# A change to a kernel

A Trainium2 kernel in raw Bass. Each change is traced through the code before it is run; then its result is given, and at the end why.

## The inputs

From the reference program:

~~~python
D_MODEL = 1024
BATCH = 1
SEQ = 512
DEPTH = 2
DEC_BATCH = 1
DEC_SEQ = 64
PAST_LEN = 512
CHUNK = 64
Q_BLOCK = 128
N_AB_LAYERS = (DEPTH + 1) // 2
N_MLA_LAYERS = DEPTH // 2
HEAD_DIM = 64
FOX_HEADS = 8
SB_HEADS = 8
FOX_W = FOX_HEADS * HEAD_DIM
SB_W = SB_HEADS * HEAD_DIM
AB_IN = 3 * FOX_W + FOX_HEADS + 3 * SB_W
AB_MIX = FOX_W + SB_W
FORGET_BIAS_INIT = 3.0
MLA_HEADS = 16
QK_NOPE = 64
QK_ROPE = 32
V_DIM = 64
Q_LORA = 384
KV_LORA = 256
MLA_DOWN = Q_LORA + KV_LORA + QK_ROPE
ROPE_BASE = 10000.0
N_GROUPS = 4
EXPERTS_PER_GROUP = 8
TOP_K_IN_GROUP = 2
EXPERT_HIDDEN = 256
DEEPNORM_ALPHA = (2 * DEPTH) ** 0.25
DEEPNORM_BETA = (8 * DEPTH) ** -0.25
LN_EPS = 1e-5
RMS_EPS = 1e-6
NEG_INF = -1e30
kernel_name = 'hybrid_fox_stickbreak_mla_hmoe_stream_step'
~~~

The reference program's inputs, by name, type and shape:

~~~text
x_prompt: float32 [1, 512, 1024]
x_sample: float32 [1, 64, 1024]
cache_fox_k: float32 [1, 1, 512, 8, 64]
cache_fox_v: float32 [1, 1, 512, 8, 64]
cache_fox_logf: float32 [1, 1, 512, 8]
cache_sb_k: float32 [1, 1, 512, 8, 64]
cache_sb_v: float32 [1, 1, 512, 8, 64]
cache_mla_ckv: float32 [1, 1, 512, 256]
cache_mla_krope: float32 [1, 1, 512, 32]
ab_w_in: float32 [1, 1024, 3080]
ab_b_forget: float32 [1, 8]
ab_w_out: float32 [1, 1024, 1024]
mla_w_down: float32 [1, 1024, 672]
mla_g_q: float32 [1, 384]
mla_g_kv: float32 [1, 256]
mla_w_uq: float32 [1, 384, 1536]
mla_w_ukv: float32 [1, 256, 2048]
mla_w_out: float32 [1, 1024, 1024]
moe_w_group: float32 [2, 1024, 4]
moe_b_group: float32 [2, 4]
moe_w_router: float32 [2, 4, 1024, 8]
moe_b_router: float32 [2, 4, 8]
moe_w_gate: float32 [2, 4, 8, 1024, 256]
moe_w_up: float32 [2, 4, 8, 1024, 256]
moe_w_down: float32 [2, 4, 8, 256, 1024]
ln_g: float32 [2, 2, 1024]
ln_b: float32 [2, 2, 1024]
~~~

## The kernel

This version passes the check below. Parts that the changes do not touch are left out, as marked.

~~~python
from contextlib import ExitStack
import concourse.bass as bass
from concourse import mybir
F32 = mybir.dt.float32
F32R = mybir.dt.float32r
I32 = mybir.dt.int32
U32 = mybir.dt.uint32
ALU = mybir.AluOpType
ACT = mybir.ActivationFunctionType
AX_X = mybir.AxisListType.X
P = 128
BANK = 512
D = 1024
J = D // P
SEQ, NEW, PAST = 512, 64, 512
T = SEQ + NEW
NT = 5
TP = NT * P
ROWS = [P, P, P, P, NEW]
KEYS = SEQ + PAST + NEW
NEW_AT = SEQ + PAST
VB = 9
KEY_RANGE = [(0, P), (0, 2 * P), (0, 3 * P), (0, 4 * P), (SEQ, KEYS)]
HD = 64
HEADS = 8
ROPE = 32
QW = HD + ROPE
Q_LORA, KV_LORA = 384, 256
JQ, JC = Q_LORA // P, KV_LORA // P
DOWN = Q_LORA + KV_LORA + ROPE
# ... lines 31 to 33 left out
CB = 64
# ... lines 35 to 47 left out
UNITS = 2 * NT
# ... lines 49 to 54 left out
def hold(eng, passed, *counts):
    for sem, count in counts:
        eng.wait_ge(sem, count)
    eng.sem_inc(passed, 1)
class Steps:
    def __init__(self, eng, sem, base=0, passed=None):
        self.eng, self.sem, self.base, self.n, self.passed = eng, sem, base, 0, passed
# ... lines 62 to 67 left out
class Core:
    def __init__(self, nc, ctx, dram):
# ... lines 70 to 76 left out
        self.k_past = dram["k_past"]
        self.v_past = dram["v_past"]
        self.w_out = dram["w_out"]
        self.w_latent_d = dram["w_latent"]
        self.w_rope_d = dram["w_rope"]
# ... lines 82 to 107 left out
        def sb(name, shape, dt=F32):
            return ctx.enter_context(nc.sbuf_tensor(name, shape, dt))
        self.psum = ctx.enter_context(nc.psum_tensor("psum", [P, 8, BANK], F32))
        self.passed = ctx.enter_context(nc.semaphore("passed"))
        self.w_out_in = [[ctx.enter_context(nc.semaphore(f"w_out_in{l}{h}")) for h in range(2)] for l in range(2)]
        self.gu_in = [[ctx.enter_context(nc.semaphore(f"gu_in{l}{n}")) for n in range(DEEP)] for l in range(2)]
        self.dn_in = [[ctx.enter_context(nc.semaphore(f"dn_in{l}{n}")) for n in range(DEEP)] for l in range(2)]
        self.g_in = [ctx.enter_context(nc.semaphore(f"g_in{l}")) for l in range(2)]
# ... lines 116 to 128 stand in the diff
        self.ones = sb("ones", [P, P])
        self.iota = sb("iota", [P, P])
        self.slot_id = sb("slot_id", [P, 2, NT])
# ... lines 132 to 141 left out
def r32(ap):
    return ap.bitcast(F32R)
def split_hi(nc, hi, a):
    return nc.scalar.activation(r32(hi), a, ACT.Copy)
def split_lo(nc, lo, a, hi):
    return nc.vector.tensor_tensor(r32(lo), a, hi, ALU.subtract)
def split_matmul(nc, dst, a, b, first, last):
    (ah, al), (bh, bl) = a, b
    nc.tensor.matmul(dst, r32(ah), r32(bh), start=first, stop=False)
    nc.tensor.matmul(dst, r32(ah), r32(bl), start=False, stop=False)
    return nc.tensor.matmul(dst, r32(al), r32(bh), start=False, stop=last)
def banks(k, first, count):
    return k.psum[:, first:first + count, :].rearrange("p b n -> p (b n)")
class Gates:
    def __init__(self, k):
# ... lines 157 to 164 left out
        at = 2 * T
# ... lines 166 to 180 left out
        self.z = banks(k, 0, 2)[0:HEADS, 0:T]
        self.trans = banks(k, 2, 1)
    def load(self, sp):
        k = self.k
# ... lines 185 to 193 stand in the diff
        k = self.k
        sp.wait_ge(self.cum_ready, 2)
        sp.dma_start(k.cum_d, self.cum).then_inc(self.out, 16)
        sp.wait_ge(self.tok_e, 4)
        sp.dma_start(k.o_logf_p.rearrange("a b (t p) h -> p (a b t) h", p=P), self.tok[:, 0:4, :]).then_inc(self.out, 16)
        sp.dma_start(k.o_logf_s.rearrange("a b t h -> (a b t) h"), self.tok[0:NEW, 4, :]).then_inc(self.out, 16)
        sp.wait_ge(self.out, 48)
    def fill(self, pool):
        k = self.k
        pool.memset(k.ident[:], 0.0).then_inc(self.filled, 1)
# ... lines 204 to 217 left out
        step(pool.affine_select(out=k.tri[:], in_=k.tri[:], compare_op=ALU.is_gt, fill=0.0, base=0, pattern=[[1, P]], channel_multiplier=-1))
        step(pool.memset(k.ones[:], 1.0))
        step(pool.iota(self.iota_i, [[1, P]], base=0, channel_multiplier=0))
# ... lines 221 to 224 left out
        step(pool.iota(self.id_i, [[T, 2], [P, NT]], base=1, channel_multiplier=1))
# ... lines 226 to 241 left out
        for n, src in enumerate((self.logf, self.cum)):
# ... lines 243 to 247 left out
    def split_x_hi(self, act):
        for j in range(J):
            if j % 2 == 0:
                act.wait_ge(self.xt_in[j // 2], 16)
            split_hi(self.nc, self.k.x_hi[:, j, :], self.k.xT[:, j, 0:T]).then_inc(self.x_hi_done, 1)
# ... lines 253 to 259 left out
    def split_x_lo(self, dve):
        for j in range(J):
            dve.wait_ge(self.x_hi_done, j + 1)
            split_lo(self.nc, self.k.x_lo[:, j, :], self.k.xT[:, j, 0:T], self.k.x_hi[:, j, :]).then_inc(self.x_lo_done, 1)
    def sums(self, dve):
# ... lines 265 to 270 left out
        v.tensor_tensor(logf[:, 0:SEQ], low[:, 0:SEQ], t_ln[:, 0:SEQ], ALU.subtract).then_inc(self.dve_step, 1)
# ... lines 272 to 274 left out
        v.tensor_tensor_scan(cum[:, 0:SEQ], ones[:, 0:SEQ], logf[:, 0:SEQ], 0.0, ALU.mult, ALU.add).then_inc(self.cum_ready, 1)
        v.tensor_tensor_scan(cum[:, SEQ:KEYS], ones[:, SEQ:KEYS], logf[:, SEQ:KEYS], 0.0, ALU.mult, ALU.add).then_inc(self.cum_ready, 1)
# ... lines 277 to 282 left out
            self.nc.vector.tensor_copy(dst[0:NEW, 4, :], self.trans[0:NEW, at + 4 * HEADS:at + 5 * HEADS]).then_inc(self.tok_e, 1)
def unit_of(u):
# ... lines 285 to 291 stand in the diff
    PAIRS, SB_PAIRS = 8, 4
    tag = "mla" if mla else "ab"
    with ExitStack() as c:
        sb = lambda n, s, d=F32: c.enter_context(nc.sbuf_tensor(f"{tag}_{n}", s, d))
# ... lines 296 to 302 left out
        if mla:
# ... lines 304 to 306 left out
            qh = [[sb(f"q{a}{h}", [QW, T]) for h in range(2)] for a in range(2)]
            kh = m["kh"]
        else:
            wp = k.wp
            w_hi = [sb(f"w_hi{a}", [P, J, P]) for a in range(2)]
# ... lines 312 to 320 stand in the diff
            rest = bias
            cumq = sb("cumq", [P, 2, NT])
            zeros = sb("zeros", [P, T])
        if mla:
# ... lines 325 to 336 stand in the diff
        def at_unit(a, u):
            h, t = u % 2, u // 2
            at = h * (EVEN + ODD) + (EVEN if t % 2 else 0)
            return a[:, at:at + WIDTH[t]]
        def room_free(sem, p, u):
            return (sem, UNITS * p + u - 3 if u >= 4 else UNITS * p)
        bank_t, bank_o = banks(k, 4, 1), banks(k, 5, 1)
        proj = banks(k, 6, 2)
        HT = T // 2
        halves = proj.rearrange("p (b n) -> p b n", b=2)[:, :, 0:HT]
        by_half = lambda a: a.rearrange("p (b n) -> p b n", b=2)
        def of_parity(each, p, par):
            return p * (each // 2) + (each - par * (each // 2))
# ... lines 350 to 364 left out
        with nc.Block() as block:
            @block.sync
            def _(sp):
                row = lambda a, at: a[bass.ds(at, 1), :, :].rearrange("a p n -> p (a n)")
                def load_w(p, n):
                    if mla:
                        hold(sp, passed, (s["projected"], STEPS * p))
                        sp.dma_start(wq[:], row(k.w_uq, p)).then_inc(s["w0_in"], 16)
                        sp.dma_start(wkv[:], row(k.w_ukv, p)).then_inc(s["w1_in"], 16)
                        return
                    hold(sp, passed, (s[f"lo{n}"], p))
# ... lines 376 to 383 stand in the diff
                        if fox_p >= 2:
                            hold(sp, passed, (s["bias_ready"], UNITS * (fox_p - 1)))
                        for h in range(2):
                            sp.dma_start(cumk[par][h], k.cum_d[bass.ds(2 * fox_p + h, 1), :].to_broadcast([P, KEYS])).then_inc(s[f"cumk_in{par}"], 16)
# ... lines 388 to 394 stand in the diff
                    sp.dma_start(o_p.rearrange("(t p) c -> p t c", p=P)[:, :, bass.ds(at * P, P)], full).then_inc(out, 16)
                    sp.dma_start(o_s[:, bass.ds(at * P, P)], new).then_inc(out, 16)
                def pair(p, par, kind, more):
                    if not more:
                        return
                    if mla:
                        if not (isinstance(p, int) and p + 2 >= PAIRS):
                            load_w(p + 2, 0)
                        return
# ... lines 404 to 414 stand in the diff
                    with sp.Fori(0, PAIRS // 2 - 1) as i:
                        pair(2 * i, 0, "mla", True)
                        pair(2 * i + 1, 1, "mla", True)
                    sp.wait_ge(m["latents_out"], 64)
# ... lines 419 to 429 stand in the diff
                            prefetch_w_out(k, sp, 0, (0,))
                    sp.wait_ge(s["probsT_ready"], UNITS * PAIRS)
                    prefetch_w_out(k, sp, 0, (1,))
                    sp.wait_ge(s["k_out"], 32 * PAIRS)
                    sp.wait_ge(s["v_out"], 32 * PAIRS)
            @block.tensor
            def _(pe):
                def banks_free(p, step, *more):
                    n = STEPS * p + step
                    hold(pe, passed, (s["proj_act"], n), (s["proj_dve"], n), *more)
# ... lines 440 to 459 stand in the diff
                        last.then_inc(s["projected"], 1)
                def project_mla(p, par, step):
                    order = list(MLA_AFTER).index(step)
# ... lines 463 to 486 left out
                    else:
                        for h in range(2):
                            for t in range(4):
                                last = turn(proj[0:QW, h * BANK + t * P:h * BANK + (t + 1) * P], h, t)
                    last.then_inc(s["projected"], 1)
                project, after = (project_mla, MLA_AFTER) if mla else (project_ab, AB_AFTER)
                def scores(p, par, u):
# ... lines 494 to 509 stand in the diff
                    n = UNITS * p + u
                    hold(pe, passed, (s["probs_ready"], n + 1) if kind == "sb" else (s["evened"], n + 1 - before_evened), (s["probsT_used"], n))
# ... lines 512 to 516 left out
                def values(p, par, t):
# ... lines 518 to 525 left out
                    last.then_inc(s["o_ready"], 1)
# ... lines 527 to 541 left out
                pe.wait_ge(s["zeroed"], n_zeroed)
                if not mla:
                    gates.products(pe)
                for step in after:
                    project(0, 0, step)
                    if step == "v1":
                        gates.turn(pe)
# ... lines 549 to 575 stand in the diff
                if not mla:
                    gates.split_x_hi(act)
                act.wait_ge(s["zeroed"], n_zeroed)
                copy = lambda dst, src, scale=1.0: nc.scalar.activation(dst, src, ACT.Copy, scale=scale)
                def copy_out(p, par, step):
                    n = STEPS * p + copied.index(step) + 1
                    waits = [(s["projected"], n)]
                    if step == "kt":
                        waits.append((s["k_out"], 32 * p))
                    if step == "vt":
                        waits.append((s["v_out"], 32 * p))
                    hold(act, passed, *waits)
                    if mla:
                        last = {
                            "q": lambda: copy(q_tok[:, 0:2, :, :].rearrange("p t h c -> p (t h c)"), proj[:, 0:4 * QW]),
                            "q4": lambda: copy(q_tok[0:NEW, 4, :, :].rearrange("p h c -> p (h c)"), proj[0:NEW, 0:2 * QW]),
                            "k": lambda: copy(kh[par][0][0:HD, 0:NEW_AT], proj[0:HD, :]),
                            "v": lambda: copy(v_all[par][:, 0:4, :].rearrange("p b c -> p (b c)"), proj[:, 0:BANK]),
                            "t4": lambda: copy(v_all[par][0:NEW, 8, :], proj[0:NEW, 0:P]),
# ... lines 595 to 613 stand in the diff
                    z = slot(u)[0:rows, 0:width]
                    hold(act, passed, (s["scores_ready"], n + 1), room_free(s["dve_step"], p, u))
                    nc.scalar.activation(at_unit(rest, u)[0:rows], z, ACT.Sigmoid, scale=-1.0).then_inc(s["soft_ready"], 1)
                    hold(act, passed, room_free(s["probsT_ready"], p, u))
                    nc.scalar.activation(at_unit(probs, u)[0:rows], z, ACT.Sigmoid).then_inc(s["scored"], 1)
                def exponent(p, u):
                    _, t, rows, _, width = unit_of(u)
# ... lines 621 to 633 left out
                def pair(p, par, kind, more):
# ... lines 635 to 644 left out
                    for u in range(UNITS):
                        turn_out(p, u)
# ... lines 647 to 652 stand in the diff
                    nc.scalar.preload_act_table(ACT.Sigmoid)
                first_copies(split, copy_out, gates_part)
                each_pair(act, pair)
            @block.vector
            def _(dve):
                v = nc.vector
                if mla:
# ... lines 660 to 668 stand in the diff
                v.memset(probsT[:, :, :, 4, :], 0.0).then_inc(s["zeroed"], 1)
                dve.wait_ge(s["zeroed"], n_zeroed)
                if not mla:
                    gates.split_x_lo(dve)
# ... lines 673 to 684 left out
                def copy_out(p, par, step):
                    n = STEPS * p + copied.index(step) + 1
                    waits = [(s["projected"], n)]
                    if step == "kt":
                        waits.append((s["k_out"], 32 * p))
                    if step == "vt":
                        waits.append((s["v_out"], 32 * p))
                    hold(dve, passed, *waits)
                    if mla:
# ... lines 694 to 699 left out
                        last = {
                            "q": lambda: v.tensor_copy(q_tok[:, 2:4, :, :].rearrange("p t h c -> p (t h c)"), proj[:, BANK:BANK + 4 * QW]),
                            "q4": q4,
                            "k": lambda: v.tensor_copy(kh[par][1][0:HD, 0:NEW_AT], proj[HD:P, :]),
                            "v": lambda: v.tensor_copy(v_all[par][:, 4:8, :].rearrange("p b c -> p (b c)"), proj[:, BANK:2 * BANK]),
                            "t4": t4,
# ... lines 706 to 717 stand in the diff
                        }[step]()
                    last.then_inc(s["proj_dve"], 1)
                    if step == "q4":
# ... lines 721 to 727 stand in the diff
                    hold(dve, passed, (s["scores_ready"], n + 1), *([(s["bias_ready"], n + 1 - UNITS * SB_PAIRS)] if kind == "fox" else []),
                         room_free(s["probs_ready"], p, u))
                    add = at_unit(bias, u)[0:rows] if kind == "fox" else m["mask"][0:rows, m["mask_width"][t] - width:m["mask_width"][t]]
                    v.tensor_tensor_reduce(out=at_unit(score, u)[0:rows], in0=slot(u)[0:rows, 0:width], in1=add,
                                           scale=-1.0 if kind == "fox" else -float(QW) ** -0.5, scalar=3e38, op0=ALU.add, op1=ALU.min,
                                           accum_out=small[0:rows, u % NT, 0:1]).then_inc(s["scored"], 1)
                def stick(p, u):
                    _, t, rows, _, width = unit_of(u)
# ... lines 736 to 743 left out
                    v.tensor_tensor(taken, taken, left[:, 1:width], ALU.mult).then_inc(s["probs_ready"], 1)
# ... lines 745 to 756 left out
                def pair(p, par, kind, more):
# ... lines 758 to 764 left out
                    else:
                        if kind == "fox":
# ... lines 767 to 771 left out
                            last.then_inc(s["cumq_ready"], 1)
# ... lines 773 to 777 left out
                    for u in range(UNITS):
# ... lines 779 to 781 left out
                        else:
                            if u + LEAD - 1 < UNITS:
                                logits(p, u + LEAD - 1, kind)
                            if u + 2 < UNITS:
                                even(p, u + 2)
# ... lines 787 to 792 stand in the diff
                if not mla:
                    gates.copy_turned(dve)
                each_pair(dve, pair)
            if not mla:
                @block.gpsimd
                def _(pool):
                    gates.fill(pool)
                    pool.wait_ge(s["zeroed"], n_zeroed)
                    fills = {x: pool.to_reg(x) for x in (NEG, 0.0, 1.0)}
                    def decay(p, par, u):
                        h, t, rows, lo, width = unit_of(u)
# ... lines 804 to 813 left out
                    def cut(p, u, room, src, fill, done):
                        _, t, rows, _, width = unit_of(u)
                        hold(pool, passed, (s[src], UNITS * p + u + 1))
                        d = at_unit(room, u)[0:rows, width - rows:width]
                        pool.affine_select(out=d, in_=d, compare_op=ALU.is_gt, fill=fills[fill], base=0, pattern=[[-1, rows]],
                                           channel_multiplier=1).then_inc(s[done], 1)
# ... lines 820 to 828 left out
def load_gate_up(k, sp, layer, expert, gu_in, parts):
    row, at = k.w_gate_up[layer, bass.ds(expert, 1)].rearrange("a p n -> p (a n)"), 0
    for part in parts:
        wide = part.shape[1] * 2 * EH
        sp.dma_start(part.rearrange("p j n -> p (j n)"), row[:, at:at + wide]).then_inc(gu_in, 16)
# ... lines 834 to 850 left out
class MixOut:
    def __init__(self, k, c, tag, layer, r):
        self.k, self.nc, self.layer, self.r = k, k.nc, layer, r
        sb = lambda n, s, d=F32: c.enter_context(k.nc.sbuf_tensor(f"{tag}_{n}", s, d))
# ... lines 855 to 858 left out
        self.w_hi, self.w_lo, self.mix_hi, self.mix_lo = room["w_hi"], room["w_lo"], room["mix_hi"], room["mix_lo"]
        small = room["small"][:, :, :].rearrange("p j n -> p (j n)")
        self.g, self.b = small[:, 0:D], small[:, D:2 * D]
        at = 2 * D
# ... lines 863 to 871 left out
        self.p_in, self.mixT_act, self.mixT_dve, self.y_ready, self.y_read, self.steps_s, self.var_done, self.inv_done, self.x_ready = (
            sem(n) for n in "p_in mixT_act mixT_dve y_ready y_read step var_done inv_done x_ready".split())
        self.xt_ready, self.xt_copied, self.logit_mm, self.logit_done, self.out_sem = (
            sem(n) for n in "xt_ready xt_copied logit_mm logit_done out".split())
        self.pad, self.blank, self.w_hi_done, self.w_lo_done = (sem(n) for n in "pad blank w_hi_done w_lo_done".split())
        self.gmax_done, self.gap_done, self.gexp_done, self.egap_done, self.hot_done, self.ranked, self.listed, self.lists_done, self.tokens_ready = (
            sem(n) for n in "gmax_done gap_done gexp_done egap_done hot_done ranked listed lists_done tokens_ready".split())
# ... lines 879 to 889 left out
        self.both = hidT.rearrange("p s j q -> p (s j q)")[:, 0:(NT + 1) * NE].rearrange("p (t e) -> p t e", t=NT + 1)
        at = 0
        def cut(width, dtype=F32):
# ... lines 893 to 901 left out
    def sync(self, sp):
        k, layer = self.k, self.layer
        if layer == 0:
            sp.dma_start(k.x[:, 0:4, :], k.x_rows[0:SEQ, :].rearrange("(t p) d -> p t d", p=P)).then_inc(self.p_in, 16)
            sp.dma_start(k.x[0:NEW, 4, :], k.x_rows[SEQ:T, :]).then_inc(self.p_in, 16)
        sp.dma_start(self.g, k.ln_g[layer, 0:1, :].to_broadcast([P, D])).then_inc(self.p_in, 16)
        sp.dma_start(self.b, k.ln_b[layer, 0:1, :].to_broadcast([P, D])).then_inc(self.p_in, 16)
# ... lines 909 to 920 left out
    def tensor(self, pe):
        k, nc = self.k, self.nc
        def out_proj(t, first, last):
# ... lines 924 to 928 left out
            for n in range(first, last):
# ... lines 930 to 933 left out
                done = split_matmul(nc, self.y(t)[0:ROWS[t], h * BANK:(h + 1) * BANK], (part(self.mix_hi), part(self.mix_lo)),
                                    (self.w_hi[h][:, j, :], self.w_lo[h][:, j, :]), j == 0, j == J - 1)
            if last == 2 * J:
                done.then_inc(self.y_ready, 1)
# ... lines 938 to 956 left out
        def ranks(n):
# ... lines 958 to 964 left out
            for d in range(1, b):
                lo = max(0, a - d)
# ... lines 967 to 991 left out
    def scalar(self, act):
        k, nc = self.k, self.nc
        def copy(t, width):
            act.wait_ge(self.xt_ready, t + 1)
            nc.scalar.activation(k.xT[:, 0:width, t * P:t * P + ROWS[t]],
                                 self.xtr[:, 0:width * P].rearrange("p (j q) -> p j q", q=P)[:, :, 0:ROWS[t]],
                                 ACT.Copy).then_inc(self.xt_copied, 1)
        def copy_mix(t):
            if t >= 2:
                act.wait_ge(self.y_ready, t - 1)
            split_hi(nc, self.mix_hi[:, t % 2, :, 0:ROWS[t]], self.mixT[:, :, t * P:t * P + ROWS[t]]).then_inc(self.mixT_act, 1)
        def store(t):
            act.wait_ge(self.x_ready, t + 1)
            act.dma_start(k.x_d[t * P:t * P + ROWS[t], :], k.x[0:ROWS[t], t, :]).then_inc(self.out_sem, 16)
        copy_mix(0)
        copy_mix(1)
        for h in range(2):
            act.wait_ge(k.w_out_in[self.layer][h], 16)
            for j in range(J):
                split_hi(nc, self.w_hi[h][:, j, :], self.w[h][:, j, :]).then_inc(self.w_hi_done, 1)
# ... lines 1012 to 1027 left out
    def vector(self, dve):
# ... lines 1029 to 1111 left out
        for h in range(2):
            for j in range(J):
                dve.wait_ge(self.w_hi_done, h * J + j + 1)
                split_lo(nc, self.w_lo[h][:, j, :], self.w[h][:, j, :], self.w_hi[h][:, j, :]).then_inc(self.w_lo_done, 1)
# ... lines 1116 to 1157 left out
        last = nc.vector.bn_stats(stats[0:r, t % 2, h, :], x[:, h * BANK:(h + 1) * BANK])
# ... lines 1159 to 1171 left out
class Extra:
    def __init__(self, k, c, tag, r, m):
        self.k, self.nc, self.r, self.m = k, k.nc, r, m
        sb = lambda n, s, d=F32: c.enter_context(k.nc.sbuf_tensor(f"{tag}_{n}", s, d))
# ... lines 1176 to 1223 left out
    def table(self, dve):
        k, v, steps, nx, r = self.k, self.nc.vector, self.m.steps, self.nx, self.r
        row = k.mix[CB:CB + 1, NT - 1, :]
        iota, xend = k.iota[CB:CB + 1, :], self.xend[CB:CB + 1, :]
        tab = row[:, 0:nx * NE].rearrange("p (n e) -> p n e", n=nx)
        at = nx * NE
        tab_f, at = row[:, at:at + NB_TAB], at + NB_TAB
        ended, at = row[:, at:at + nx // TRIP], at + nx // TRIP
# ... lines 1232 to 1266 left out
def mixture(k, tag, layer, r, combined):
    nc, passed = k.nc, k.passed
    with ExitStack() as c:
        lend_places(k, c, layer)
        sb = lambda n, s, d=F32: c.enter_context(nc.sbuf_tensor(f"{tag}_{n}", s, d))
# ... lines 1272 to 1291 left out
        xgT_ready, silu_ready, hid_ready, hid_turned, hidT_ready, y_act, y_dve, xi_done, yi_done = (
            sem(n) for n in "xgT_ready silu_ready hid_ready hid_turned hidT_ready y_act y_dve xi_done yi_done".split())
# ... lines 1294 to 1305 left out
        def done(sems, b, s, trip, ring):
            n, held = place(b, s, trip, ring)
            return sems[n], held
        def since(sem, count):
            return [(sem, count)] if not isinstance(count, int) or count > 0 else []
# ... lines 1311 to 1320 left out
    with ExitStack() as c:
        after = combined(c)
        with nc.Block() as block:
            @block.sync
            def _(sp):
# ... lines 1326 to 1349 left out
                sp.dma_start(r["g"], k.ln_g[layer, 1:2, :].to_broadcast([P, D])).then_inc(r["g_in"], 16)
                sp.dma_start(r["b"], k.ln_b[layer, 1:2, :].to_broadcast([P, D])).then_inc(r["g_in"], 16)
# ... lines 1352 to 1354 left out
            def _(pool):
                m.gpsimd(pool)
                def column(table, held, done, b, s):
                    if isinstance(b, int):
                        return table[:, b:b + 1]
                    pool.tensor_copy(held[s][:], table[:, bass.ds(b, 1)]).then_inc(done, 1)
                    return held[s][:, 0:1]
                def gather(b, s=0, trip=0, copied=None):
# ... lines 1363 to 1367 left out
                    pool.indirect_dma_start(out=xg[n], out_offset=None, in_=k.x_d[:, :],
                                            in_offset=bass.IndirectOffsetOnAxis(ap=idx, axis=0),
                                            bounds_check=T - 1, oob_is_err=False).then_inc(x_in[n], 16)
                def scatter(b, s=0, trip=0, copied=None):
# ... lines 1372 to 1376 left out
                    pool.indirect_dma_start(out=k.y_d[:, :], out_offset=bass.IndirectOffsetOnAxis(ap=idx, axis=0),
                                            in_=yo[n], in_offset=None, bounds_check=2 * T - 1, oob_is_err=False).then_inc(y_out[n], 16)
# ... lines 1379 to 1451 left out
                def last(b, s, trip):
                    turn_hid(b, s, trip)
                    down(b, s, trip)
# ... lines 1455 to 1457 left out
            def _(act):
# ... lines 1459 to 1463 left out
                def out(b, s, trip):
                    n, held = place(b, s, trip, YRING)
                    hold(act, passed, done(dn_used, b, s, trip, DEEP), *since(y_out[n], 16 * (held - 1)))
                    nc.scalar.activation(yo[n][:, 0:BANK], y(s)[0:CB, :], ACT.Copy).then_inc(y_act, 1)
# ... lines 1468 to 1478 left out
            def _(dve):
# ... lines 1480 to 1489 left out
                def out(b, s, trip):
                    n, held = place(b, s, trip, YRING)
                    hold(dve, passed, done(dn_used, b, s, trip, DEEP), *since(y_out[n], 16 * (held - 1)))
                    nc.vector.tensor_copy(yo[n][:, BANK:D], y(s)[CB:P, :]).then_inc(y_dve, 1)
# ... lines 1494 to 1518 left out
                def last(b, s, trip):
                    copy_h(b, s, trip)
                    out(b, s, trip)
                each_block(dve, step, copy_x, last)
                after["vector"](dve)
def combine(k, c, tag, r, m=None):
    nc = k.nc
    half = ROPE // 2
    sb = lambda n, s, d=F32: c.enter_context(nc.sbuf_tensor(f"{tag}_{n}", s, d))
# ... lines 1528 to 1532 left out
    steps_s, centre, centred, squares, inv, inv_step, x_ready, out_sem = (
        sem(n) for n in "step centre centred squares inv inv_step x_ready out".split())
# ... lines 1535 to 1547 left out
    def sync(sp):
        def load_y(t):
            for c_ in range(2):
                at = c_ * T + t * P
# ... lines 1552 to 1559 stand in the diff
            for t in range(NT):
                sp.wait_ge(x_ready, t + 1)
                dst = k.o_y_p[0, t * P:(t + 1) * P, :] if t < 4 else k.o_y_s[0, :, :]
# ... lines 1563 to 1571 left out
        sp.dma_start(m["ckvT"][:, :, SEQ:NEW_AT], k.ckv_past).then_inc(past_in, 16)
        for h in range(4):
            sp.dma_start(m["kh"][h // 2][h % 2][HD:QW, SEQ:NEW_AT], k.kr_past).then_inc(past_in, 16)
# ... lines 1575 to 1580 left out
    def vector(dve):
        v = nc.vector
        steps = Steps(dve, steps_s)
        def add(t):
# ... lines 1585 to 1590 left out
            v.tensor_scalar(sums[0:rows, t, 1:2], sums[0:rows, t, 0:1], -1.0 / D, None, ALU.mult).then_inc(centre, 1)
# ... lines 1592 to 1637 left out
                last = v.tensor_copy(m["kh"][h // 2][h % 2][HD:QW, at:at + rows], tr[0:ROPE, BANK + 2 * P:BANK + 2 * P + rows])
# ... lines 1639 to 1652 left out
    def gpsimd(pool):
        def inverse(t):
            rows = ROWS[t]
            pool.wait_ge(squares, t + 1)
            pool.tensor_scalar(sums[0:rows, t, 2:3], sums[0:rows, t, 2:3], 1.0 / D, LN_EPS, ALU.mult, ALU.add).then_inc(inv_step, 1)
# ... lines 1658 to 1669 left out
        pool.memset(m["mask"][0:HD, m["mask_width"][0] - HD:m["mask_width"][0]], NEG).then_inc(filled, 1)
# ... lines 1671 to 1720 left out
    def tensor(pe):
# ... lines 1722 to 1730 left out
        def down(t):
            pe.wait_ge(xt_act, t + 1)
            if t == 0:
                pe.wait_ge(k.w_latent_in, 32)
# ... lines 1735 to 1743 stand in the diff
            rows = ROWS[t]
            pe.wait_ge(normed, t + 1)
            if t:
# ... lines 1747 to 1752 left out
            nc.tensor.transpose(tr[0:ROPE, BANK + 2 * P:BANK + 2 * P + rows], kr[0:rows, t, :], k.ident[0:rows, 0:rows]).then_inc(turned, 1)
# ... lines 1754 to 1763 left out
    sb = lambda n, s, d=F32: k.ctx.enter_context(k.nc.sbuf_tensor(f"moe{layer}_{n}", s, d))
# ... lines 1765 to 1768 left out
def lend_places(k, c, layer):
    with ExitStack() as early:
        sb = lambda n, s: early.enter_context(k.nc.sbuf_tensor(f"mix{layer}_{n}", s, F32))
        w_hi, w_lo = [sb(f"w_hi{h}", [P, J, BANK]) for h in range(2)], [sb("w_lo0", [P, J, BANK])]
        k.mix_rooms = {"w_hi": w_hi, "w_lo": w_lo, "small": sb("small", [P, J - 2, 2 * EH])}
# ... lines 1774 to 1804 left out
    sb = lambda n, s, d=F32: c.enter_context(k.nc.sbuf_tensor(f"mla_{n}", s, d))
    m.update({"wq": sb("wq", [P, JQ, 2 * QW]), "wkv": sb("wkv", [P, JC, 2 * P]), "ckv": sb("ckv", [P, NT, KV_LORA]), "kr": sb("kr", [P, NT, ROPE]), "cqT": sb("cqT", [P, JQ, TP]), "ckvT": sb("ckvT", [P, JC, KEYS]),
                 "kh": [[sb(f"kh{a}{h}", [QW, KEYS]) for h in range(2)] for a in range(2)], "mask": sb("mask", [P, 704]),
# ... lines 1808 to 1867 left out
    rows = lambda n: dram[n].rearrange("a b t h d -> (a b t) (h d)")
# ... lines 1869 to 1873 left out
~~~

## The check

Each version is built for the chip and then run in the instruction-level simulator with its race detector on. The run must end, and the outputs must be finite and agree with the reference within bounds. A version can fail by a data race, a semaphore race, a deadlock, NaN or inf, wrong values, a read of memory that it has not written, or a refusal by the build. The simulator fills memory that was never written with NaN and refuses most reads of bytes that still belong to an earlier tile.

## Change 1, to the kernel above

~~~diff
--- before.py
+++ after.py
@@ -116,13 +116,13 @@
         self.signals = []
         self.sb = sb
         self.xT = sb("xT", [P, J, TP])
-        self.mix = sb("mix", [P, NT, D])
+        mix_room = sb("mix", [P, J * DOWN])
+        self.mix = mix_room[:, 0:NT * D].rearrange("p (t d) -> p t d", t=NT)
         self.ident = sb("ident", [P, P])
         self.cum_tok = sb("cum_tok", [P, NT, HEADS])
         self.half = sb("half", [P, 1])
         self.logits = sb("logits", [P, NT, GROUPS + NE])
-        self.w_latent = self.mix[:, :, :].rearrange("p t d -> p (t d)").rearrange("p (j n) -> p j n", j=J)
-        self.w_rope = sb("w_rope", [P, J, ROPE])
+        self.w_latent = mix_room[:].rearrange("p (j n) -> p j n", j=J)
         self.w_latent_in = ctx.enter_context(nc.semaphore("w_latent_in"))
         self.glog = sb("glog", [P, NT, 8])
         self.tri = sb("tri", [P, P])
@@ -185,9 +185,9 @@
         sp.dma_start(self.wf, k.w_f).then_inc(self.wf_in, 16)
         for b in range(4):
             sp.dma_start(k.xT[:, 2 * b:2 * b + 2, 0:T], k.x_t[:, 2 * b:2 * b + 2, :]).then_inc(self.xt_in[b], 16)
-        for n in range(3):
+        for n in AB_WEIGHTS:
             sp.dma_start(k.wp[n][:].rearrange("p j n -> p (j n)"), k.w_ab[n]).then_inc(k.wp_in[n], 16)
-            if n == 0:
+            if n == AB_WEIGHTS[0]:
                 sp.dma_start(self.bf, k.b_f).then_inc(self.f_in, 16)
                 sp.dma_start(self.logf[:, SEQ:NEW_AT], k.logf_past).then_inc(self.f_in, 16)
     def store(self, sp):
@@ -285,7 +285,10 @@
     h, t = u % 2, u // 2
     lo, hi = KEY_RANGE[t]
     return h, t, ROWS[t], lo, hi - lo
-AB_AFTER = {"q0": -1, "q1": 0, "k0": 2, "k1": 3, "kt": 4, "v0": 5, "v1": 7, "vt": 8}
+AB_AFTER = {"v0": -1, "v1": 0, "vt": 2, "q0": 3, "q1": 5, "k0": 6, "k1": 7, "kt": 8}
+AB_WEIGHTS = (2, 0, 1)
+AB_ROOM = (1, 0, 0)
+PAST_AT = T
 MLA_AFTER = {"q": -1, "q4": 0, "k": 2, "v": 4, "t4": 6, "t": 8}
 def attend(k, mla, m, gates=None):
     nc, passed = k.nc, k.passed
@@ -312,9 +315,11 @@
             w_lo = [sb(f"w_lo{a}", [P, J, P]) for a in range(2)]
             room = k.xT[:, :, :].rearrange("p j n -> p (j n)")
             cumk = [[room[:, (2 * a + h) * KEYS:(2 * a + h + 1) * KEYS] for h in range(2)] for a in range(2)]
-            qh = [[sb(f"q{a}{h}", [P, T]) for h in range(2)] for a in range(2)]
-            kT = [sb(f"kT{a}", [P, KEYS]) for a in range(2)]
-            kh = [[kT[a], kT[a]] for a in range(2)]
+            q_hi = [sb(f"q_hi{h}", [P, T]) for h in range(2)]
+            q_lo = [sb(f"q_lo{h}", [P, T]) for h in range(2)]
+            k_both = [sb(f"k_both{h}", [P, KEYS]) for h in range(2)]
+            k_past = sb("k_past", [P, PAST])
+            kT = sb("kT", [P, T])
             vT = sb("vT", [P, T])
             k_tok = sb("k_tok", [P, NT, P])
             bias = sb("bias", [P, ROOM])
@@ -325,12 +330,12 @@
             names = ("zeroed projected proj_act proj_dve scores_ready scored probs_ready probsT_ready "
                      "probsT_used o_ready o_done dve_step rot_step roped evened")
         else:
-            names = ("zeroed hi0 hi1 hi2 lo0 lo1 lo2 kp_in0 kp_in1 vp_in0 vp_in1 cumk_in0 cumk_in1 cumq_ready projected proj_act proj_dve k_out v_out "
+            names = ("zeroed hi0 hi1 hi2 lo0 lo1 lo2 kp_in kp_hi kp_lo q_hi_done k_hi_done vp_in0 vp_in1 cumk_in0 cumk_in1 cumq_ready projected proj_act proj_dve k_out v_out "
                      "scores_ready scored bias_ready bias_step probs_ready probsT_ready probsT_used o_ready o_done "
                      "dve_step soft_ready masked beta_cut evened")
         s = {n: sem(n) for n in names.split()}
         s.update({f"w{n}_in": w_in for n, w_in in enumerate(m["w_in"] if mla else k.wp_in)})
-        n_zeroed = 5 if mla else 8
+        n_zeroed = 5 if mla else 6
         STEPS = 6 if mla else 5
         before_evened = 0 if mla else UNITS * SB_PAIRS
         slot = lambda u: banks(k, SCORE_BANK[u], 2 if u // 2 == NT - 1 else 1)
@@ -376,8 +381,8 @@
                     sp.dma_start(wp[n][:].rearrange("p j n -> p (j n)"), row(k.w_ab, p * 3 + n)).then_inc(s[f"w{n}_in"], 16)
                 def load_past(p, par, fox):
                     if not isinstance(p, int) or p:
-                        hold(sp, passed, (s["o_ready"], NT * (p - 1)))
-                    sp.dma_start(kT[par][:, SEQ:NEW_AT], row(k.k_past, p)).then_inc(s[f"kp_in{par}"], 16)
+                        hold(sp, passed, (s["o_ready"], NT * (p - 1)), (s["kp_lo"], p))
+                    sp.dma_start(k_past[:], row(k.k_past, p)).then_inc(s["kp_in"], 16)
                     sp.dma_start(v_all[par][:, 4:8, :].rearrange("p b n -> p (b n)"), row(k.v_past, p)).then_inc(s[f"vp_in{par}"], 16)
                     if fox:
                         fox_p = p - SB_PAIRS
@@ -388,7 +393,7 @@
                 def store(p, par, kind, kv):
                     o_p, o_s = k.o_kv[kind][kv], k.o_kv[kind][kv + 2]
                     at = p - SB_PAIRS if kind == "fox" else p
-                    done = STEPS * p + (5 if kv else 3)
+                    done = STEPS * p + (2 if kv else 5)
                     hold(sp, passed, (s["proj_act"], done), (s["proj_dve"], done))
                     full, new = (v_all[par][:, 0:4, :], v_all[par][0:NEW, 8, :]) if kv else (k_tok[:, 0:4, :], k_tok[0:NEW, 4, :])
                     out = s["v_out"] if kv else s["k_out"]
@@ -404,11 +409,11 @@
                     last_w = isinstance(p, int) and p + 2 >= PAIRS
                     kind = "fox" if p + 1 >= SB_PAIRS else "sb"
                     load_past(p + 1, 1 - par, kind == "fox")
-                    for n in range(3):
+                    for n in AB_WEIGHTS:
                         if not last_w:
                             load_w(p + 2, n)
+                    store(p + 1, 1 - par, kind, 1)
                     store(p + 1, 1 - par, kind, 0)
-                    store(p + 1, 1 - par, kind, 1)
                 if mla:
                     load_w(1, 0)
                     prefetch_w_out(k, sp, 1, (0, 1))
@@ -419,11 +424,11 @@
                 else:
                     gates.load(sp)
                     load_past(0, 0, False)
-                    for n in range(3):
+                    for n in AB_WEIGHTS:
                         load_w(1, n)
+                    store(0, 0, "sb", 1)
+                    gates.store(sp)
                     store(0, 0, "sb", 0)
-                    gates.store(sp)
-                    store(0, 0, "sb", 1)
                     for p in range(PAIRS):
                         pair(p, p % 2, None, p + 1 < PAIRS)
                         if p == SB_PAIRS:
@@ -440,20 +445,19 @@
                 def project_ab(p, par, step):
                     n = "qkv".index(step[0])
                     if step[1] == "t":
-                        banks_free(p, 2 if n == 1 else 4)
+                        banks_free(p, 4 if n == 1 else 1)
+                        src = kT if n == 1 else vT
                         for t in range(NT):
-                            at = NEW_AT if (t == 4 and n == 1) else t * P
-                            src = kT[par] if n == 1 else vT
-                            last = nc.tensor.transpose(proj[0:ROWS[t], t * P:(t + 1) * P], src[:, at:at + ROWS[t]], k.ident[:])
+                            last = nc.tensor.transpose(proj[0:ROWS[t], t * P:(t + 1) * P], src[:, t * P:t * P + ROWS[t]], k.ident[:])
                         last.then_inc(s["projected"], 1)
                         return
                     half = int(step[1])
                     if half == 0:
-                        banks_free(p, (0, 1, 3)[n], (s[f"lo{n}"], p + 1))
+                        banks_free(p, (2, 3, 0)[n], (s[f"lo{n}"], p + 1))
                     for j in range(4 * half, 4 * half + 4):
                         for b in range(2):
                             at = slice(b * HT, (b + 1) * HT)
-                            last = split_matmul(nc, halves[:, b, :], (w_hi[(par + n) % 2][:, j, :], w_lo[(par + n) % 2][:, j, :]),
+                            last = split_matmul(nc, halves[:, b, :], (w_hi[(par + AB_ROOM[n]) % 2][:, j, :], w_lo[(par + AB_ROOM[n]) % 2][:, j, :]),
                                                 (k.x_hi[:, j, at], k.x_lo[:, j, at]),
                                                 j == 0, j == J - 1)
                     if half:
@@ -494,16 +498,22 @@
                     h, t, rows, lo, width = unit_of(u)
                     n = UNITS * p + u
                     if u == 0:
-                        hold(pe, passed, (s["proj_act"], STEPS * (p + 1)), (s["proj_dve"], STEPS * (p + 1)),
-                             *([] if mla else [(s[f"kp_in{par}"], of_parity(16, p, par))]))
+                        hold(pe, passed, (s["proj_act"], STEPS * (p + 1)), (s["proj_dve"], STEPS * (p + 1)))
                     elif u >= LEAD:
                         used = u - 3 + (u % 2) if u >= UNITS - 2 else u - 4
-                        hold(pe, passed, (s["scored"], n - u + used + 1))
-                    q = qh[par][h][0:QW, t * P:t * P + rows] if mla else qh[par][h][:, t * P:t * P + rows]
-                    key = kh[par][h][0:QW, lo:lo + width] if mla else kh[par][h][:, lo:lo + width]
-                    last = nc.tensor.matmul(slot(u)[0:rows, 0:min(width, BANK)], q, key[:, 0:min(width, BANK)], start=True, stop=True)
-                    if width > BANK:
-                        last = nc.tensor.matmul(slot(u)[0:rows, BANK:width], q, key[:, BANK:width], start=True, stop=True)
+                        hold(pe, passed, (s["scored"], n - u + used + 1), *([(s["kp_lo"], p + 1)] if u == UNITS - 2 and not mla else []))
+                    at_t = slice(t * P, t * P + rows)
+                    if mla:
+                        q, key = qh[par][h][0:QW, at_t], kh[par][h][0:QW, lo:lo + width]
+                        last = nc.tensor.matmul(slot(u)[0:rows, 0:min(width, BANK)], q, key[:, 0:min(width, BANK)], start=True, stop=True)
+                        if width > BANK:
+                            last = nc.tensor.matmul(slot(u)[0:rows, BANK:width], q, key[:, BANK:width], start=True, stop=True)
+                    else:
+                        pieces = [(0, width, 0)] if t < 4 else [(0, PAST, PAST_AT), (PAST, width, SEQ)]
+                        for q, first in ((q_hi[h], True), (q_lo[h], False)):
+                            for a, b, at in pieces:
+                                last = nc.tensor.matmul(slot(u)[0:rows, a:b], r32(q[:, at_t]), r32(k_both[h][:, at:at + b - a]),
+                                                        start=first, stop=not first)
                     last.then_inc(s["scores_ready"], 1)
                 def turn(p, u, kind):
                     _, t, rows, _, _ = unit_of(u)
@@ -549,27 +559,27 @@
                 if not mla:
                     pe.wait_ge(gates.tok_e, 4)
                 each_pair(pe, pair)
-            copied = list(MLA_AFTER) if mla else ["q1", "k1", "kt", "v1", "vt"]
+            copied = list(MLA_AFTER) if mla else ["v1", "vt", "q1", "k1", "kt"]
             after_of = MLA_AFTER if mla else AB_AFTER
             def splits(split, p, par, u):
                 if mla:
                     return
                 last = lambda ahead: isinstance(p, int) and p + ahead >= PAIRS
                 if u == 1 and not last(1):
-                    split(p + 1, 1 - par, 2)
-                if u == 4 and not last(2):
+                    split(p + 1, 1 - par, 1)
+                if u == 6 and not last(2):
+                    split(p + 2, par, 2)
+                if u == 8 and not last(2):
                     split(p + 2, par, 0)
-                if u == 8 and not last(2):
-                    split(p + 2, par, 1)
             def first_copies(split, copy_out, gates_part):
                 if not mla:
+                    split(0, 0, 2)
                     split(0, 0, 0)
-                    split(0, 0, 1)
                     gates_part()
                 for step in copied:
                     copy_out(0, 0, step)
                     if not mla:
-                        {"q1": lambda: split(0, 0, 2), "k1": lambda: split(1, 1, 0), "v1": lambda: split(1, 1, 1)}.get(step, lambda: None)()
+                        {"v1": lambda: split(0, 0, 1), "q1": lambda: split(1, 1, 2), "k1": lambda: split(1, 1, 0)}.get(step, lambda: None)()
             @block.scalar
             def _(act):
                 nc.scalar.preload_act_table_set("natural_log_exp_and_others")
@@ -595,19 +605,31 @@
                             "t": lambda: copy(qh[par][0][:, 0:SEQ], proj[0:QW, 0:BANK]),
                         }[step]()
                     else:
+                        def q1():
+                            copy(by_half(r32(q_hi[0][0:HD, :])), halves[0:HD], HD ** -0.5)
+                            copy(by_half(r32(q_hi[1][HD:P, :])), halves[HD:P], HD ** -0.5).then_inc(s["q_hi_done"], 1)
+                            copy(by_half(r32(q_hi[0][HD:P, :])), halves[0:HD], HD ** -0.5)
+                            return copy(by_half(r32(q_hi[1][0:HD, :])), halves[HD:P], HD ** -0.5)
+                        def k1():
+                            copy(by_half(r32(k_both[0][0:HD, 0:T])), halves[0:HD])
+                            copy(by_half(r32(k_both[1][HD:P, 0:T])), halves[HD:P]).then_inc(s["k_hi_done"], 1)
+                            return copy(by_half(kT[:]), halves)
                         last = {
-                            "q1": lambda: copy(by_half(qh[par][0][0:HD, :]), halves[0:HD], HD ** -0.5),
-                            "k1": lambda: copy(kT[par][:, 0:HT], halves[:, 0, :]),
+                            "q1": q1, "k1": k1,
                             "kt": lambda: copy(k_tok[:, 0:4, :].rearrange("p t c -> p (t c)"), proj[:, 0:BANK]),
                             "v1": lambda: copy(vT[:, 0:HT], halves[:, 0, :]),
                             "vt": lambda: copy(v_all[par][:, 0:4, :].rearrange("p t c -> p (t c)"), proj[:, 0:BANK]),
                         }[step]()
                     last.then_inc(s["proj_act"], 1)
                 def split(p, par, n):
-                    used = STEPS * (p - 1) + (2, 4)[n] if n < 2 else STEPS * p + 1
-                    waits = [] if isinstance(p, int) and p == 0 and n < 2 else [(s["projected"], used)]
+                    used = STEPS * p + 1 if n == 1 else STEPS * (p - 1) + (4, 0, 3)[n]
+                    waits = [] if isinstance(p, int) and p == 0 and n != 1 else [(s["projected"], used)]
                     hold(act, passed, (s[f"w{n}_in"], 16 * (p + 1)), *waits)
-                    split_hi(nc, w_hi[(par + n) % 2][:], wp[n][:]).then_inc(s[f"hi{n}"], 1)
+                    split_hi(nc, w_hi[(par + AB_ROOM[n]) % 2][:], wp[n][:]).then_inc(s[f"hi{n}"], 1)
+                def split_past(p):
+                    hold(act, passed, (s["kp_in"], 16 * (p + 1)), (s["scores_ready"], UNITS * p))
+                    copy(r32(k_both[0][0:HD, PAST_AT:]), k_past[0:HD, :])
+                    copy(r32(k_both[1][HD:P, PAST_AT:]), k_past[HD:P, :]).then_inc(s["kp_hi"], 1)
                 def shares(p, u):
                     _, t, rows, _, width = unit_of(u)
                     n = UNITS * p + u
@@ -647,6 +669,8 @@
                         if u + LEAD - 1 < UNITS:
                             ahead(p, u + LEAD - 1)
                         copies(u)
+                        if u == 0 and not mla:
+                            split_past(p)
                         splits(split, p, par, u)
                 def gates_part():
                     gates.logs(act)
@@ -660,9 +684,8 @@
                     v.memset(q_tok[NEW:P, 4, :, :], 0.0).then_inc(s["zeroed"], 1)
                     v.memset(small[:], 0.0).then_inc(s["zeroed"], 1)
                 else:
-                    for a in range(2):
-                        v.memset(qh[a][0][HD:P, :], 0.0).then_inc(s["zeroed"], 1)
-                        v.memset(qh[a][1][0:HD, :], 0.0).then_inc(s["zeroed"], 1)
+                    v.memset(q_lo[0][HD:P, :], 0.0).then_inc(s["zeroed"], 1)
+                    v.memset(q_lo[1][0:HD, :], 0.0).then_inc(s["zeroed"], 1)
                     v.memset(zeros[:], 0.0).then_inc(s["zeroed"], 1)
                 for a in range(2):
                     v.memset(v_all[a][NEW:P, 8, :], 0.0).then_inc(s["zeroed"], 1)
@@ -706,12 +729,16 @@
                             "t": lambda: v.tensor_copy(qh[par][1][:, 0:SEQ], proj[0:QW, BANK:2 * BANK]),
                         }[step]()
                     else:
+                        def q1():
+                            hold(dve, passed, (s["q_hi_done"], p + 1))
+                            v.scalar_tensor_tensor(by_half(r32(q_lo[0][0:HD, :])), halves[0:HD], HD ** -0.5, by_half(q_hi[0][0:HD, :]), ALU.mult, ALU.subtract)
+                            return v.scalar_tensor_tensor(by_half(r32(q_lo[1][HD:P, :])), halves[HD:P], HD ** -0.5, by_half(q_hi[1][HD:P, :]), ALU.mult, ALU.subtract)
                         def k1():
-                            v.tensor_copy(kT[par][:, HT:SEQ], halves[:, 1, 0:SEQ - HT])
-                            return v.tensor_copy(kT[par][:, NEW_AT:KEYS], halves[:, 1, SEQ - HT:HT])
+                            hold(dve, passed, (s["k_hi_done"], p + 1))
+                            v.tensor_tensor(by_half(r32(k_both[0][HD:P, 0:T])), halves[0:HD], by_half(k_both[0][0:HD, 0:T]), ALU.subtract)
+                            return v.tensor_tensor(by_half(r32(k_both[1][0:HD, 0:T])), halves[HD:P], by_half(k_both[1][HD:P, 0:T]), ALU.subtract)
                         last = {
-                            "q1": lambda: v.tensor_scalar(by_half(qh[par][1][HD:P, :]), halves[HD:P], HD ** -0.5, None, ALU.mult),
-                            "k1": k1,
+                            "q1": q1, "k1": k1,
                             "kt": lambda: v.tensor_copy(k_tok[0:NEW, 4, :], proj[0:NEW, BANK:BANK + P]),
                             "v1": lambda: v.tensor_copy(vT[:, HT:T], halves[:, 1, :]),
                             "vt": lambda: v.tensor_copy(v_all[par][0:NEW, 8, :], proj[0:NEW, BANK:BANK + P]),
@@ -721,7 +748,11 @@
                         rotate(p)
                 def split(p, par, n):
                     hold(dve, passed, (s[f"hi{n}"], p + 1))
-                    split_lo(nc, w_lo[(par + n) % 2][:], wp[n][:], w_hi[(par + n) % 2][:]).then_inc(s[f"lo{n}"], 1)
+                    split_lo(nc, w_lo[(par + AB_ROOM[n]) % 2][:], wp[n][:], w_hi[(par + AB_ROOM[n]) % 2][:]).then_inc(s[f"lo{n}"], 1)
+                def split_past(p):
+                    hold(dve, passed, (s["kp_hi"], p + 1))
+                    split_lo(nc, k_both[0][HD:P, PAST_AT:], k_past[0:HD, :], k_both[0][0:HD, PAST_AT:])
+                    split_lo(nc, k_both[1][0:HD, PAST_AT:], k_past[HD:P, :], k_both[1][HD:P, PAST_AT:]).then_inc(s["kp_lo"], 1)
                 def logits(p, u, kind):
                     _, t, rows, _, width = unit_of(u)
                     n = UNITS * p + u
@@ -787,6 +818,8 @@
                         if u >= 3 and u % 2:
                             finish(p, u // 2 - 1, kind)
                         copies(u)
+                        if u == 1 and not mla:
+                            split_past(p)
                         splits(split, p, par, u)
                     finish(p, NT - 1, kind)
                 first_copies(split, copy_out, lambda: gates.sums(dve))
@@ -1552,8 +1585,8 @@
                 sp.dma_start(ys[t][0:ROWS[t], c_, :], k.y_d[at:at + ROWS[t], :]).then_inc(y_in[c_][t], 16)
         load_y(0)
         if m is not None:
-            sp.dma_start(k.w_latent, k.w_latent_d).then_inc(k.w_latent_in, 16)
-            sp.dma_start(k.w_rope[:], k.w_rope_d).then_inc(k.w_latent_in, 16)
+            sp.dma_start(k.w_latent[:, :, 0:DOWN - ROPE], k.w_latent_d).then_inc(k.w_latent_in, 16)
+            sp.dma_start(k.w_latent[:, :, DOWN - ROPE:], k.w_rope_d).then_inc(k.w_latent_in, 16)
         for t in range(1, NT):
             load_y(t)
         if m is None:
@@ -1735,9 +1768,9 @@
             if t >= 2:
                 pe.wait_ge(normed, t - 1)
                 pe.wait_ge(squared, t - 1)
-            for lo, hi, w in ((0, BANK, k.w_latent[:, :, 0:BANK]), (BANK, DOWN - ROPE, k.w_latent[:, :, BANK:]), (DOWN - ROPE, DOWN, k.w_rope)):
+            for lo, hi in ((0, BANK), (BANK, DOWN)):
                 for j in range(J):
-                    last = nc.tensor.matmul(z(t)[0:ROWS[t], lo:hi], k.xT[:, j, t * P:t * P + ROWS[t]], w[:, j, :],
+                    last = nc.tensor.matmul(z(t)[0:ROWS[t], lo:hi], k.xT[:, j, t * P:t * P + ROWS[t]], k.w_latent[:, j, lo:hi],
                                             start=(j == 0), stop=(j == J - 1))
             last.then_inc(z_ready, 1)
         def turn(t):
~~~

### Trace

1. Hunks in order.
 - Core: `mix` becomes a view of `mix_room` [P, 5376]. `w_latent` covers all of it and `w_rope` is dropped.
 - Gates.load: weight order becomes `AB_WEIGHTS`.
 - Constants: `AB_AFTER` order is now v, q, k. `AB_ROOM` and `PAST_AT` are new.
 - attend buffers: `q_hi`, `q_lo`, `k_both`, `k_past` and `kT`, one copy each.
 - Semaphores: `kp_in`, `kp_hi`, `kp_lo`, `q_hi_done`, `k_hi_done`. `n_zeroed` goes from 8 to 6.
 - sync: `load_past` waits, store counts and store order change.
 - tensor: bank counts, transposes and `scores` in F32R pieces.
 - scalar: `q1`, `k1`, split counts, `split_past`.
 - vector: memsets, `q1`, `k1`, `split_past`.
 - combine: two DMAs into `w_latent`, one matmul group per bank.

2. `mix_room`: 8*672 = 5376 floats against 5120, and `w_rope` gave back 8*32 = 256, so this room is even. Columns 0:640 and 640:672 are filled by two DMAs, 32 in total. `down` opens with `pe.wait_ge(k.w_latent_in, 32)`, so both land before the read. The second group writes z columns 512 to 671, inside its bank, with one start at j = 0. Closed.

3. attend space: the old q and kT took 4*576 + 2*1088 = 4480 floats. The new set takes 4*576 + 2*1088 + 512 + 576 = 5568, an increase of 4352 bytes per partition. The total cannot be formed, because many declarations are left out.

4. `n_zeroed`: two `q_lo` memsets, `zeros`, two `v_all`, one `probsT` make 6. Matches.

5. Weight rooms. Projected counts per pair are v1=1, vt=2, q1=3, k1=4, kt=5. Pair 0 puts v in room 0, q in room 1 and k in room 0. Splitting k needs v used: `STEPS * p + 1`. Pair 1 puts v in room 1 after q of pair 0, count 3, and q in room 0 after k, count 4: `(4, 0, 3)[n]`. Pair 1's k goes to room 1 after its own v, count 6. Middle pair 4: v waits 5*3+3 = 18, which is q1 of pair 3. Pair 7's q waits 5*6+4 = 34, k1 of pair 6. All agree.

6. Could the splits hang? In pair p, k of p+1 is split at u = 1 and needs projected 5(p+1)+1, which is v1 after unit 0. At u = 6, v of p+2 needs q1, placed after unit 5. At u = 8, q of p+2 needs k1, placed after unit 7. `load_w(p+2, 1)` holds `lo1` at p+2, met by that u = 1 split. No cycle shows.

7. `banks_free`: v 0, vt 1, q 2, k 3, kt 4, matching the copy order. Stores wait 5p+2 for v and 5p+5 for k. At the start `gates.store` sits before the k store and waits `tok_e` 4, which DVE produces after its first copies. Those wait `k_out` 0, so no loop. `gates.turn` now follows the second projection. DVE runs `gates.sums` before any copy, and PE has issued `gates.products` before projecting. Closed as far as printed.

8. `k_past`: load of pair 1 waits `kp_lo` 1, after DVE has read pair 0's keys. ACT waits `kp_in` 16(p+1) and `scores_ready` 10p, so pair p-1's scores no longer read `k_both`. DVE waits `kp_hi`. PE waits `kp_lo` p+1 at u = 8, and unit 9 follows it. First trip 1, middle (p = 4) 5, last 8. Is a hang possible? DVE's u = 1 call needs early scores only, on the printed lines. Closed.

9. Score algebra: q_hi has the high part in both halves, `k_both` has high and low, and `q_lo` is zero opposite the low half. The sum is hi*hi + hi*lo + lo*hi. For t = 4, columns 0:512 come from 576:1088 and 512:576 from 512:576, the old key order. Each bank receives its own start before its `q_lo` accumulation. Values look right.

10. Single copies: does the next pair's q1 overwrite `q_hi` under scores 9? The copy waits `projected` for q1, placed after unit 5. The Trainium skill's tensor page says matmuls complete in program order, so this holds if scores 9 precede that projection. The PE pair loop is left out; `k1`, after unit 7, has more slack. No finding.

11. `q1` across two engines. ACT issues four copies. The second, from `halves[HD:P]`, carries `.then_inc(s["q_hi_done"], 1)`. The third reads `halves[0:HD]`, both banks 6 and 7, partitions 0 to 63. DVE holds `q_hi_done` at p+1 and then reads `halves[0:HD]`, the same banks and the same partitions. Does anything order ACT's third copy against DVE's first? DVE waits only `projected` and `q_hi_done`, and ACT's third copy waits for nothing. ACT's fourth copy and DVE's second share partitions 64 to 127 in the same way.

12. Are two reads harmless? The Trainium skill's PSUM page says no: a ScalarE read with a VectorE read on one bank and quadrant raised the collision error in every execute, with reads returning wrong data. The removed lines kept the engines apart: old q1 used 0:64 against 64:128, and old k1 used bank 6 against bank 7.

13. `k1` repeats it. `k_hi_done` fires on the second copy. ACT then runs `copy(by_half(kT[:]), halves)` over all partitions of both banks, while DVE subtracts from `halves[0:HD]` and then `halves[HD:P]`. Nothing orders them. In pair 0 and every later pair both engines start from the same increment, so overlap is the normal schedule. The other steps (`v1`, `vt`, `kt`) still use separate banks.

14. Operands: DVE inputs from SBUF and PSUM start on matching partitions, with one PSUM input each. In `split_past` both SBUF inputs start at 0, or both at 64, so no quadrant mismatch. `q_lo` zeros are written as F32 and read as F32R. The Trainium skill does not say whether a build objects.

15. Weighing: counts, rooms and score algebra hold. The unordered ACT and DVE reads of banks 6 and 7 in `q1` come first, in pair 0, then those in `k1`. What stays open is whether the check counts two reads as a bank conflict, since no data is written there. The forecast is a PSUM bank conflict at the first `q1`, with a pass the alternative.

Verdict before the run: it fails with a data race (chance of passing: 42 in 100).

### Result

The version failed with a data race.

~~~text
PsumBankConflict: PSUM bank conflict (core 0): DVE READ(psum) and the earlier Activation READ(psum) both use PSUM bank 6, partitions 0-31, and nothing orders them: the earlier instruction is Activation instruction #19 and engine DVE is only synchronized with Activation instructions through #18.
Prior Instruction I-2353 : ACT Activation out=[dt.float32r@ab_q_hi0_set+36864:[[576, 64], [1, 576]]] in=[dt.float32@psum_set+3072:[[4096, 64], [512, 2], [1, 288]], 0, 0.125, 0] func=ActivationFunctionType.Copy 
Current Instruction I-3278 : DVE TensorScalarPtr out=[dt.float32r@ab_q_lo0_set:[[576, 64], [1, 576]]] in=[dt.float32@psum_set+3072:[[4096, 64], [512, 2], [1, 288]], 0.125, dt.float32@ab_q_hi0_set:[[576, 64], [1, 576]]] op0=AluOpType.mult reverse0=False op1=AluOpType.subtract reverse1=False apply_transpose=False is_tensor_scalar_addr=False is_scalar_tensor_tensor=True is_tensor_tensor_scan=False negate_second_output=False 
~~~

## Trying a fix

Steps 11 and 13 found it. Activation #19, I-2353, is `q1`'s third copy; #18 carries `q_hi_done`; DVE I-3278 is the first `q_lo` subtraction, on bank 6. Waiting for `proj_act` at `n` covers every ACT read; `k1` needs the same. Both early signals then lapse.

~~~diff
--- before.py
+++ after.py
@@ -331,5 +331,5 @@
                      "probsT_used o_ready o_done dve_step rot_step roped evened")
         else:
-            names = ("zeroed hi0 hi1 hi2 lo0 lo1 lo2 kp_in kp_hi kp_lo q_hi_done k_hi_done vp_in0 vp_in1 cumk_in0 cumk_in1 cumq_ready projected proj_act proj_dve k_out v_out "
+            names = ("zeroed hi0 hi1 hi2 lo0 lo1 lo2 kp_in kp_hi kp_lo vp_in0 vp_in1 cumk_in0 cumk_in1 cumq_ready projected proj_act proj_dve k_out v_out "
                      "scores_ready scored bias_ready bias_step probs_ready probsT_ready probsT_used o_ready o_done "
                      "dve_step soft_ready masked beta_cut evened")
@@ -608,10 +608,10 @@
                         def q1():
                             copy(by_half(r32(q_hi[0][0:HD, :])), halves[0:HD], HD ** -0.5)
-                            copy(by_half(r32(q_hi[1][HD:P, :])), halves[HD:P], HD ** -0.5).then_inc(s["q_hi_done"], 1)
+                            copy(by_half(r32(q_hi[1][HD:P, :])), halves[HD:P], HD ** -0.5)
                             copy(by_half(r32(q_hi[0][HD:P, :])), halves[0:HD], HD ** -0.5)
                             return copy(by_half(r32(q_hi[1][0:HD, :])), halves[HD:P], HD ** -0.5)
                         def k1():
                             copy(by_half(r32(k_both[0][0:HD, 0:T])), halves[0:HD])
-                            copy(by_half(r32(k_both[1][HD:P, 0:T])), halves[HD:P]).then_inc(s["k_hi_done"], 1)
+                            copy(by_half(r32(k_both[1][HD:P, 0:T])), halves[HD:P])
                             return copy(by_half(kT[:]), halves)
                         last = {
@@ -731,9 +731,9 @@
                     else:
                         def q1():
-                            hold(dve, passed, (s["q_hi_done"], p + 1))
+                            hold(dve, passed, (s["proj_act"], n))
                             v.scalar_tensor_tensor(by_half(r32(q_lo[0][0:HD, :])), halves[0:HD], HD ** -0.5, by_half(q_hi[0][0:HD, :]), ALU.mult, ALU.subtract)
                             return v.scalar_tensor_tensor(by_half(r32(q_lo[1][HD:P, :])), halves[HD:P], HD ** -0.5, by_half(q_hi[1][HD:P, :]), ALU.mult, ALU.subtract)
                         def k1():
-                            hold(dve, passed, (s["k_hi_done"], p + 1))
+                            hold(dve, passed, (s["proj_act"], n))
                             v.tensor_tensor(by_half(r32(k_both[0][HD:P, 0:T])), halves[0:HD], by_half(k_both[0][0:HD, 0:T]), ALU.subtract)
                             return v.tensor_tensor(by_half(r32(k_both[1][0:HD, 0:T])), halves[HD:P], by_half(k_both[1][HD:P, 0:T]), ALU.subtract)
~~~

`n` is 5p+3 for `q1` and 5p+4 for `k1`, and ACT raises `proj_act` on the last copy of each step, so all its bank reads precede DVE's. ACT's remaining copies wait for nothing, so no new cycle arises; the next `proj_act` increment follows `proj_dve` through PE. A second fault may be hidden: single `q_hi` and `k_both` buffers rest on the left-out PE order. A pass is the likelier outcome. Chance of passing: 70 in 100.

The patched version passed the check.

The run confirms the cure in the simulator, not on a chip, where the patched version was not run. The hunks for `q1` and `k1` were run together, so neither is proven alone. The split into high and low parts stays. Given up is overlap: the first subtraction of `q1`, on partitions 0 to 63, now also waits for ScalarE's fourth copy, on 64 to 127, which it need not.

## Why change 1 failed

The deciding rule is the one that step 12 takes from the PSUM page: two engines on one bank and quadrant must be ordered, reads included. Before the change, disjoint partitions in `q1` and disjoint banks in `k1` stood in for a wait.

A run on a chip would be harmed if the reads overlap: the page measured `PSUM_COLLISION` on 20 of 20 executes for such a pair of reads, and colliding readers mostly get wrong data. This kernel on a chip: not run.

The trace in hindsight. The forecast before the run was right. Step 11 decided it: it names the third copy and VectorE's first read; step 12 adds the read-against-read rule.

One claim is loose. Step 13, "both engines start from the same increment": both hold the same `projected` count first, but only VectorE then waits on `q_hi_done` or `k_hi_done`; ScalarE's third copy waits for nothing.

The message settles step 15's doubt: two reads do count. The pass settles step 14's F32 zeros read as F32R, and step 3's space, for build and simulator.

Step 13's second fault in `k1` is real by the same rule, though the run stopped earlier. The patched version mends it with the same wait on `proj_act`.

Step 10 rested on the left-out PE pair loop; the pass shows no fault there in the simulator.

To carry over. When one engine's PSUM evacuation is given further reads after the increment that releases another engine, check each later read, by bank and 32-partition quadrant, against every access of the other engine that nothing orders with it; two reads conflict too.
